# A change to a kernel

A Trainium2 kernel in raw Bass. Each change is traced through the code before it is run; then its result is given, and at the end why.

## The inputs

From the reference program:

~~~python
D_MODEL = 2048
BATCH = 1
SEQ = 256
DEPTH = 1
PLE_DIM = 256
A_HEADS = 16
A_KV_GROUPS = 4
A_REP = A_HEADS // A_KV_GROUPS
HEAD_DIM = 64
A_WIDTH = A_HEADS * HEAD_DIM
A_KV_WIDTH = A_KV_GROUPS * HEAD_DIM
CMP_LEN = 32
CMP_STRIDE = 16
CMP_RATIO = CMP_LEN // CMP_STRIDE
SEL_BLOCK = 64
SEL_TOP_N = 16
WINDOW = 512
Q_BLOCK = 128
FORCE_BONUS = 1000.0
B_WIDTH = D_MODEL // 2
B_GROUPS = 8
B_GROUP_DIM = B_WIDTH // B_GROUPS
B_CHUNK = 128
N_BRANCHES = 2
NEG = -1e30
EPS = 1e-6
IN_SPLITS = [A_WIDTH,
             6 * A_KV_WIDTH,
             3 * A_HEADS,
             A_WIDTH,
             2 * B_WIDTH,
             B_WIDTH,
             N_BRANCHES * D_MODEL]
IN_WIDTH = int(sum(IN_SPLITS))
SPLIT_IDX = [int(c) for c in np.cumsum(IN_SPLITS)[:-1]]
DEPTH_2 = 2
N_META = 16
GRID_W = 64
EPS_2 = 1e-5
N_EVEN = (DEPTH_2 + 1) // 2
N_ODD = DEPTH_2 // 2
SSD_HEAD_DIM = 64
SSD_WIDTH = D_MODEL
SSD_HEADS = SSD_WIDTH // SSD_HEAD_DIM
SSD_GROUPS = 8
SSD_STATE = 128
def setup_inputs(seed=0):
    out = dict(first_inputs(seed))
    for name, value in second_inputs(seed + 1).items():
        if name != "x":
            out[name + "_2"] = value
    return out
def setup_inputs(seed=0):
    import zlib
    import numpy as np
    out = dict(_drawn_inputs(seed))
    spreads = {}
    factors = {'cmp_pe_k': 8.0,
     'cmp_w1_k': 3.673,
     'cmp_w2_k': 3.627,
     'cmp_pe_v': 5.703,
     'ln_v_g': 7.526,
     'ln_v_b': 8.0,
     'sgu_b': 4.974,
     'e_norm_g_2': 3.155,
     'e_conv_b_2': 3.18,
     'e_ssd_norm_g_2': 4.87,
     'e_dw_b_2': 7.323,
     'e_ln_g_2': 8.0,
     'e_ln_b_2': 8.0,
     'o_norm_g_2': 8.0,
     'o_rpb_2': 8.0,
     'final_norm_g_2': 22.166,
     'e_D_2': 37.911}
    for name, (base, spread) in spreads.items():
        noise = np.random.default_rng([zlib.crc32(name.encode()), seed]).standard_normal(out[name].shape)
        drawn = base * np.exp(spread * noise) if base else spread * noise
        out[name] = __import__('jax').numpy.asarray(drawn.astype(out[name].dtype))
    for name, factor in factors.items():
        out[name] = (out[name] * factor).astype(out[name].dtype)
    return out
~~~

## The kernel

This version passes the check below. Parts that the changes do not touch are left out, as marked.

~~~python
from contextlib import ExitStack
import concourse.bass as bass
from concourse import mybir
F = mybir.dt.float32
R = mybir.dt.float32r
ALU = mybir.AluOpType
ACT = mybir.ActivationFunctionType
AX = mybir.AxisListType
ds = bass.ds
P = 128
D = 2048
DT = D // P
S1 = 256
META = 16
T2 = S1 + META
HD = 64
NEG = -1e30
UNITS = 32
HEADS, GROUPS = 16, 4
CMP_LEN, CMP_STRIDE = 32, 16
NC = S1 // CMP_STRIDE - 1
# ... lines 22 to 26 left out
SH, SG, SN = 32, 8, 128
# ... lines 28 to 42 left out
R_CW = R_DW + K31
# ... lines 44 to 48 left out
SEED = 3
# ... lines 50 to 57 left out
        self.name, self.its, self.chunks, self.pairs, self.c0, self.p0 = name, its, chunks, pairs, c0, p0
# ... lines 59 to 88 left out
class Steps:
    def __init__(self, eng, sem):
        self.eng, self.sem, self.n = eng, sem, 0
    def do(self, ins):
        ins.then_inc(self.sem, 1)
        self.n += 1
    def sync(self, back=0):
        self.eng.wait_ge(self.sem, self.n - back)
def build(nc, A, out):
    with ExitStack() as ctx:
# ... lines 99 to 101 left out
        def S(name):
            if name not in sems:
                sems[name] = ctx.enter_context(nc.semaphore(name))
            return sems[name]
# ... lines 106 to 110 left out
        RES = sb("residual", [P, DT, T2])
        PC = sb("param_cols", [P, DT, NROW])
        ident = sb("ident", [P, P])
# ... lines 114 to 121 left out
        small = sb("small", [P, 64])
# ... lines 123 to 125 left out
        ps = ctx.enter_context(nc.psum_tensor("ps", [P, 8, 512], F))
        def ar(off, *dims):
            n = 1
            for d in dims:
                n *= d
            assert off + n <= AN, (off, dims)
            v = arena[:, off:off + n]
            if len(dims) == 1:
                return v
            names = "abcd"[:len(dims)]
            kw = {names[i]: dims[i] for i in range(len(dims))}
            return v.rearrange(f"p ({' '.join(names)}) -> p {' '.join(names)}", **kw)
        SQX = ar(16724, 2, 4, T2)
# ... lines 139 to 142 left out
        KX = ar(6144, 4, S1)
# ... lines 144 to 151 left out
        KB = ar(18900, 2, NC, CMP_LEN)
# ... lines 153 to 157 left out
        KCD = ar(17376, GROUPS, NC)
# ... lines 159 to 183 left out
        GU = ar(0, DT, T2)
# ... lines 185 to 188 left out
        ROWS = ar(q, 2, 2, 2, T2)
        TRI = ar(q, 2, 3, T2)
        q += 2176
        SEG = ar(q, 2, 1088)
# ... lines 193 to 205 left out
        alog = ar(15240 + 192 * 7, 2 * SH)
        dtb = ar(15240 + 192 * 7 + 64, 2 * SH)
        CF = ar(13056 + 4352, 2, T2)
        TMP = ar(16724, 2, 2, T2)
        CS = ar(20080, T2)
        KT = ar(0, DT, T2)
# ... lines 212 to 222 stand in the diff
        XF = ar(4352, DT, S1)
        tab_dram = nc.dram_tensor("rpb_table", [SH, 7, P], F, kind="Internal").ap()
        bias_dram = nc.dram_tensor("bias_by_column", [SH, GRID, 7, GRID], F, kind="Internal").ap()
        cum_dram = nc.dram_tensor("cum_rows", [2 * SH, T2], F, kind="Internal").ap()
        W_in = A["w_in"][0].rearrange("(t p) n -> p t n", p=P)
        W_ein = A["e_w_in_2"][0].rearrange("(t p) n -> p t n", p=P)
# ... lines 229 to 249 left out
        acc_free = S("acc_free")
        src_ready, mh_ready, ml_ready = S("src_ready"), S("mh_ready"), S("ml_ready")
# ... lines 252 to 267 left out
        def load_chunk(sp_eng, s, i, dst, src):
# ... lines 269 to 271 left out
            sp_eng.dma_start(dst, src).then_inc(landed[c % RING], 16)
        def load_stream(sp_eng, name, between=None):
# ... lines 274 to 276 left out
            for i in range(s.chunks):
                r = row + 8 * (i % per)
                at = col + 256 * (i // per)
# ... lines 280 to 282 left out
        def split_hi(act, c, n):
# ... lines 284 to 290 left out
            nc.scalar.activation(half_view(whi[c % 2], c, n), half_view(raw[c % RING], c, n), ACT.Copy).then_inc(hi_ready, 1)
# ... lines 292 to 319 left out
        def multiply(pe, s, i, n, NT, off=0, tile0=0, need=None):
# ... lines 321 to 324 left out
            if n == 0 and i % cpp == 0 and s.p0 + j >= 2:
                pe.wait_ge(acc_free, s.p0 + j - 1)
# ... lines 327 to 347 left out
        def natural(pe, name, toks, n):
            s = ST[name]
            c = s.c0
            pe.wait_ge(acc_free, s.p0 - 1)
# ... lines 352 to 365 left out
        def split_op_act(act, name, src, hi, per, free_at=0, only=None):
# ... lines 367 to 369 left out
            for g in range(n) if only is None else [only]:
                act.wait_ge(src_ready, g0 + g + 1)
                nc.scalar.activation(hi(g), src(g), ACT.Copy).then_inc(mh_ready, 1)
# ... lines 373 to 391 left out
        def norm_pe(pe, name, NT, bank=4):
# ... lines 393 to 399 left out
        def norm_dve(dve, v, name, NT, eps, bank=4, width=D):
            e = NORM[name]
            for g in range(4):
                dve.wait_ge(norm_sq, 4 * e + g + 1)
                nc.vector.tensor_tensor(SQX[:, g % 2, 0:2, 0:NT], SQX[:, g % 2, 0:2, 0:NT], SQX[:, g % 2, 2:4, 0:NT],
                                        ALU.add).then_inc(norm_half, 1)
            dve.wait_ge(norm_sqfree, 4 * e + 4)
            nc.vector.tensor_scalar(ms[:, 0:NT], ps[:, bank, 0:NT], 1.0 / width, eps, ALU.mult,
                                    ALU.add).then_inc(norm_ms, 1)
# ... lines 409 to 411 left out
        def apply_dve(dve, v, name, src, row, NT, off=0, dst=None):
            g0, _ = SPL[name]
            at = (lambda g: SQX[:, g % 2, :, 0:NT]) if dst is None else dst
            for g in range(5):
                if g < 4:
                    if g >= 2 and dst is None:
                        dve.wait_ge(ml_ready, g0 + g - 1)
                    for t in range(4):
                        ins = nc.vector.scalar_tensor_tensor(
                            out=at(g)[:, t, :], in0=src(g)[:, t, :], scalar=PC[:, 4 * g + t, row:row + 1],
                            in1=rstd[:, 0:NT], op0=ALU.mult, op1=ALU.mult)
                    ins.then_inc(src_ready, 1)
# ... lines 424 to 427 left out
        def _(sp_eng):
# ... lines 429 to 442 left out
            for n in ("kvc", "qa", "qb", "kvs"):
                load_stream(sp_eng, n)
            s = ST["gate"]
            load_chunk(sp_eng, s, 0, raw[s.c0 % RING][:, 0:DT * 48].rearrange("p (t n) -> p t n", t=DT),
                       W_in[:, :, C_GATE:C_ZA])
            for n in ("kvw", "zuz", "merge"):
                load_stream(sp_eng, n)
            s = ST["ple"]
            for i in range(2):
                load_chunk(sp_eng, s, i, raw[(s.c0 + i) % RING][:, :].rearrange("p (t n) -> p t n", t=2),
                           W_ple[:, :, 1024 * i:1024 * i + 1024])
            for n in ("upa", "upb", "out1", "pgate", "gv"):
                load_stream(sp_eng, n)
            s = ST["dt"]
            load_chunk(sp_eng, s, 0, raw[s.c0 % RING][:, 0:DT * 64].rearrange("p (t n) -> p t n", t=DT),
                       W_ein[:, :, E_DT:E_ZB])
            for n in ("gg", "xs", "bc"):
                load_stream(sp_eng, n)
            sp_eng.wait_ge(S("cum_rows_ready"), 2)
            for d in range(2):
                nc.sync.dma_start(cum_dram[d * SH:(d + 1) * SH, :], CF[0:SH, d, :]).then_inc(S("cum_stored"), 16)
            sp_eng.wait_ge(S("cum_stored"), 32)
            sp_eng.wait_ge(S("tri_free"), 1)
            def load_rows(G):
                for hp in range(2):
                    sp_eng.wait_ge(S("rows_used"), G * 4 + (2 * hp - 2 + SEED))
                    src = bass.AP(cum_dram.tensor, G * (4 * T2) + hp * 2 * T2,
                                  [[0, P], [SH * T2, 2], [T2, 2], [1, T2]])
                    nc.sync.dma_start(ROWS[:, hp], src).then_inc(S(f"rows_landed_{hp}"), 16)
            load_stream(sp_eng, "zb2", between=lambda i: load_rows(i // 2) if i % 2 else None)
# ... lines 473 to 494 stand in the diff
                load_chunk(sp_eng, s, i, wide[(s.c0 + i) % RING], W_oin[:, r:r + 8, at:at + 256])
                bias_after(i)
            load_stream(sp_eng, "z3", between=lambda i: bias_after(s.chunks + i))
            load_stream(sp_eng, "o3")
            for part in range(4):
                cols = slice(512 * part, 512 * part + 512)
                sp_eng.wait_ge(S("out_ready"), 2 * part + 2)
                nc.sync.dma_start(out[0].rearrange("(t p) n -> p t n", p=P)[:, :, cols], onat[:, :, cols]) \
                    .then_inc(S("out_stored"), 16)
            sp_eng.wait_ge(S("out_stored"), 4 * 16)
        @block.gpsimd
        def _(pool):
# ... lines 507 to 517 left out
            diag(ident, ALU.is_equal, 1)
            diag(triF, ALU.is_ge, 1)
            diag(triB, ALU.is_ge, -1)
            for h in range(HEADS):
                sl = 2.0 ** (-8.0 * (h + 1) / HEADS)
                nc.gpsimd.memset(slopes[:, h:h + 1], sl)
                ins = nc.gpsimd.memset(nslopes[:, h:h + 1], -sl)
            ins.then_inc(S("slopes_ready"), 1)
            def zero_w1(j):
# ... lines 527 to 529 left out
                pool.sem_inc(S("w1_zeroed"), 1)
# ... lines 531 to 563 left out
            pool.sem_inc(S("masks_ready"), 1)
# ... lines 565 to 578 left out
            g.do(nc.gpsimd.memset(BIAS, 0.0))
# ... lines 580 to 582 left out
                m = MW[GRID * half:GRID * (half + 1), :]
                g.do(nc.gpsimd.affine_select(out=m[:, 0:48], in_=m[:, 0:48], compare_op=ALU.is_ge, fill=NEG, base=8,
                                             pattern=[[1, 48]], channel_multiplier=-1))
                g.sync()
                g.do(nc.gpsimd.affine_select(out=m[:, 16:64], in_=m[:, 16:64], compare_op=ALU.is_ge, fill=NEG,
                                             base=7 - 16, pattern=[[-1, 48]], channel_multiplier=1))
# ... lines 589 to 596 stand in the diff
                ins.then_inc(S("bias_ready"), 1)
            side("o3")
        @block.scalar
        def _(act):
            a = Steps(act, S("act_step"))
            def side(name, evac=None, **kw):
# ... lines 603 to 608 left out
            def copy_to(dst, fn, NT, scale=1.0):
                def evac(j, par):
                    nc.scalar.activation(tiles(dst, j), ps[:, pairof(par), 0:NT], fn,
                                         scale=scale).then_inc(acc_free, 1)
                return evac
            def via_tmp(fn, name, NT):
                def evac(j, par):
                    if TMPC[name] + j >= 2:
                        act.wait_ge(S("tmp_used"), TMPC[name] + j - 1)
                    nc.scalar.activation(TMP[:, par, :, 0:NT], ps[:, pairof(par), 0:NT], fn).then_inc(acc_free, 1)
                return evac
            for half in range(2):
                src = bass.AP(A["e_D_2"].tensor, half, [[0, HD], [2, DT]])
                nc.scalar.dma_start(Dcol[HD * half:HD * (half + 1), :], src, allow_slow_non_contiguous=True).then_inc(S("d_landed"), 16)
            halves(act, "act", 0)
            halves(act, "act", 1)
            def load_w1(j):
                act.wait_ge(S("w1_zeroed"), j + 1)
                nm = "kv"[j]
                for half in range(2):
# ... lines 629 to 631 left out
                    nc.scalar.dma_start(W2[j][o, HD * half:HD * (half + 1)], A[f"cmp_w2_{nm}"][0]).then_inc(S(f"w1_landed_{nm}"), 16)
# ... lines 633 to 653 left out
            nc.scalar.activation(gates[:, :, :], ps[:, 2 * (ST["gate"].p0 % 2), 0:96].rearrange("p (a n) -> p a n", a=2),
                                 ACT.Sigmoid).then_inc(acc_free, 1)
            act.wait_ge(S("masks_ready"), 1)
            act.wait_ge(S("vcn_ready"), 1)
            for h in range(HEADS):
                r = NC * (h % 8)
                nc.scalar.dma_start(VCB[r:r + NC, h // 8, (h % 8) * HD:(h % 8 + 1) * HD],
                                    VCN[0:NC, (h // 4) * HD:(h // 4 + 1) * HD]).then_inc(S("vcb_landed"), 16)
            act.wait_ge(S("cmp_shifted"), 1)
            nc.scalar.activation(Pc, Pc, ACT.Exp).then_inc(S("cmp_exp"), 1)
            def kvw_extra(i):
                if i == 2:
                    act.wait_ge(S("pct_psum"), 1)
                    nc.scalar.activation(PcT[0:120], ps[0:120, 6, :].rearrange("p (a b n) -> p a b n", a=2, b=2),
                                         ACT.Copy).then_inc(S("pct_ready"), 1)
            side("kvw", copy_to(qkvT[:, 16:20], ACT.Copy, S1), extra=kvw_extra)
            for i in range(4):
                act.wait_ge(S("oc_psum"), i + 1)
                nc.scalar.activation(ON[:, i // 2, 512 * (i % 2):512 * (i % 2) + 512], ps[:, 4 + i, :],
                                     ACT.Copy).then_inc(S("oc_ready"), 1)
            zu = ST["zuz"]
            def zuz_to(j):
# ... lines 676 to 678 left out
                nc.scalar.activation(dst, ps[:, pairof((zu.p0 + j) % 2), 0:S1], ACT.Copy).then_inc(acc_free, 1)
            def attn_exp(U):
# ... lines 681 to 684 left out
                nc.scalar.activation(Eb[:, b, 0:P], SCb[:, b, 0:P], ACT.Exp, bias=small[:, 2 * b:2 * b + 1],
                                     accum_out=small[:, 8 + 2 * b:9 + 2 * b])
                nc.scalar.activation(Eb[:, b, P:384], SCb[:, b, P:384], ACT.Exp, bias=small[:, 2 * b + 1:2 * b + 2],
                                     accum_out=small[:, 9 + 2 * b:10 + 2 * b]).then_inc(S("a_exp"), 1)
            split_hi(act, zu.c0 + 2, 0)
            for U in range(UNITS):
# ... lines 691 to 700 left out
                nc.scalar.activation(PTb[:, U % 2, :], ps[:, 6, 0:384], ACT.Copy).then_inc(S("a_pt"), 1)
# ... lines 702 to 705 left out
            act.wait_ge(acc_free, ST["merge"].p0)
            mg = ST["merge"]
            for m in range(mg.chunks):
# ... lines 709 to 712 left out
                if m % 2 == 1:
# ... lines 714 to 716 left out
                    nc.scalar.activation(dst, ps[:, pairof((mg.p0 + j) % 2), 0:S1],
                                         ACT.Copy if j < 8 else ACT.Sigmoid).then_inc(acc_free, 1)
# ... lines 719 to 734 left out
                if m == 9:
                    for i in range(4):
                        act.wait_ge(S("vn_psum"), i + 1)
                        nc.scalar.activation(VN[:, i // 2, 4 * (i % 2):4 * (i % 2) + 4, :],
                                             ps[:, 4 + i, :].rearrange("p (a n) -> p a n", a=4), ACT.Copy).then_inc(S("vn_ready"), 1)
# ... lines 740 to 744 left out
            for i in range(2):
                for j in range(4 * i, 4 * i + 4):
                    act.wait_ge(S("ple_psum"), j + 1)
                    nc.scalar.activation(PLEb[:, 2 * j:2 * j + 2, :], ps[:, pairof((s.p0 + j) % 2), 0:S1], ACT.Copy).then_inc(acc_free, 1)
# ... lines 749 to 768 left out
            def pgate(j, par):
                nc.scalar.activation(tiles(G2, j), ps[:, pairof(par), 0:S1], ACT.Sigmoid).then_inc(acc_free, 1)
# ... lines 771 to 784 left out
            nc.scalar.activation(sp[1], sp[1], ACT.Exp, scale=-1.0).then_inc(S("sp_exp"), 1)
            nc.scalar.activation(alog, alog, ACT.Exp).then_inc(S("sp_exp"), 1)
            side("gg", via_tmp(ACT.Sigmoid, "gg", T2))
            side("xs")
            act.wait_ge(acc_free, ST["bc"].p0)
# ... lines 790 to 793 left out
            act.wait_ge(acc_free, ST["zb2"].p0)
# ... lines 795 to 799 left out
            def zb2_to(G):
                def evac(par):
                    dst = ZB2.rearrange("p (h i) n -> p i h n", h=2)[:, ds(G + 0, 1)].rearrange("p a h n -> p (a h) n")
                    nc.scalar.activation(dst, ps[:, pairof(par), 0:T2], ACT.Copy).then_inc(acc_free, 1)
                return evac
            for it in range(SG // 2):
                for gg in range(2):
                    G = 2 * it + gg
                    nc.scalar.activation(BS, XBC[:, ds(G + 16, 1), :].rearrange("p a n -> p (a n)"), ACT.Copy)
                    nc.scalar.activation(CS, XBC[:, ds(G + 24, 1), :].rearrange("p a n -> p (a n)"), ACT.Copy)
                    nc.scalar.activation(XST, XS[:, ds(G * 2 + 0, 2), :], ACT.Copy).then_inc(S("staged"), 1)
# ... lines 811 to 814 left out
                    act.sem_inc(S("xnat_ready"), 1)
                    for h in range(4):
                        act.wait_ge(S("seg_ready"), G * 4 + (h + 1))
                        nc.scalar.activation(SEG[:, h % 2, 0:800], SEG[:, h % 2, 0:800], ACT.Exp)
                        nc.scalar.activation(SEG[0:META, h % 2, 800:1088], SEG[0:META, h % 2, 800:1088], ACT.Exp).then_inc(S("seg_exp"), 1)
# ... lines 820 to 824 left out
            act.wait_ge(acc_free, ST["z2"].p0)
            nc.scalar.activation(ZB2, ZB2, ACT.Silu).then_inc(S("zb2_silu"), 1)
            act.wait_ge(S("y_used"), 2 * SG + SEED)
# ... lines 828 to 840 left out
            def cf_steps(i):
# ... lines 842 to 849 left out
                if 8 <= i < 12:
                    act.wait_ge(S("cf_scaled"), i - 7)
                    for t in range(4 * i - 32, 4 * i - 28):
                        ins = nc.scalar.activation(GU[:, t, :], GU[:, t, :], ACT.Silu, bias=PC[:, t, R_LNB:R_LNB + 1])
                    ins.then_inc(S("cf_silu"), 1)
# ... lines 855 to 865 left out
            def vo_copies(tq):
                for kt in range(3):
                    i = 3 * tq + kt
                    act.wait_ge(S("vo_psum"), i + 1)
                    n = P if kt < 2 else META
                    nc.scalar.activation(VO[0:n, kt, 512 * tq:512 * tq + 512], ps[0:n, 4 + i % 4, :],
                                         ACT.Copy).then_inc(S("vo_ready"), 1)
            side("v", copy_to(KT, ACT.Copy, T2), extra=lambda i: vo_copies(i // 4 - 1) if i in (4, 8, 12) else None)
            kq, z3 = ST["kq"], ST["z3"]
            def odd_evac(j):
                if j < kq.pairs:
                    pair_wait(act, kq, j)
                    par = (kq.p0 + j) % 2
                    if j % 2 == 0:
                        nc.scalar.activation(tiles(KT, j // 2), ps[:, pairof(par), 0:T2], ACT.Copy).then_inc(acc_free, 1)
                    else:
                        nc.scalar.activation(tiles(QO, j // 2), ps[:, pairof(par), 0:S1], ACT.Copy, scale=HD ** -0.5).then_inc(acc_free, 1)
                else:
                    j -= kq.pairs
# ... lines 885 to 902 stand in the diff
                if i == 0:
                    vo_copies(3)
                if i % 2 == 0 and i >= 2:
                    odd_evac(i // 2 - 1)
                if 0 <= i - 5 < SH:
                    soft_exp(i - 5)
                if i >= 6:
                    pt_copies(i - 6)
                split_hi(act, kq.c0 + i + 2, 0)
            split_hi(act, kq.c0 + SH + 7, 1)
            odd_evac(SH // 2 + 2)
            for i in range(SH + 6, SH + 16):
                if i == SH + 15:
                    for gq in range(2):
                        split_op_act(act, "o3", op(QO, S1), op(MH, S1), 4, z3.end - 1, only=gq)
                halves(act, "act", kq.c0 + i + 2)
                if i % 2 == 1:
                    odd_evac(i // 2)
                if i == SH + 10:
                    for j in range(3):
                        z = tiles(KT[:, :, 0:S1], j)
                        nc.scalar.activation(z, z, ACT.Silu).then_inc(S("z3_silu"), 1)
            for gq in range(2, 4):
                split_op_act(act, "o3", op(QO, S1), op(MH, S1), 4, z3.end, only=gq)
# ... lines 927 to 930 left out
        def _(dve):
# ... lines 932 to 942 left out
            for n in ("n_acc", "rows_used"):
                dve.sem_inc(S(n), SEED)
# ... lines 945 to 958 left out
            def blocks(j):
# ... lines 960 to 962 left out
                for half in range(2):
                    src = qkvT[:, 8 + 2 * j + half, :]
                    win = bass.AP(src.tensor, src.offset, [src.ap[0], [CMP_STRIDE, NC], [1, CMP_LEN]])
                    ins = V.tensor_tensor(KB[:, half], win, peT[:, j:j + 1, :].to_broadcast([P, NC, CMP_LEN]), ALU.add)
                ins.then_inc(S("kb_ready"), 1)
            side("kvc")
            dve.wait_ge(acc_free, ST["qa"].p0)
# ... lines 970 to 974 left out
            for gg in range(GROUPS):
                o = HD * (gg % 2)
                for half in range(2):
                    ins = V.tensor_scalar(KCD[HD * half:HD * (half + 1), gg, :],
                                          ps[o:o + HD, 5, NC * (gg // 2):NC * (gg // 2 + 1)], 1.0, None, ALU.mult)
            ins.then_inc(S("kcd_ready"), 1)
# ... lines 981 to 996 left out
            def swap_halves(br, t):
                src = qkvT[:, 12 + 4 * br + t, :]
                V.tensor_copy(KX[0:HD, 2 * br + t, :], src[HD:P])
                V.tensor_copy(KX[HD:P, 2 * br + t, :], src[0:HD]).then_inc(S("kx_ready"), 1)
            kw = ST["kvw"]
            for i in range(kw.chunks):
                halves(dve, "dve", kw.c0 + i + 2)
                if i == 0:
# ... lines 1005 to 1010 left out
                    dve.wait_ge(acc_free, ST["kvw"].p0)
# ... lines 1012 to 1018 left out
            dve.wait_ge(acc_free, ST["zuz"].p0)
# ... lines 1020 to 1024 left out
            def attn_soft(U):
# ... lines 1026 to 1029 left out
                V.scalar_tensor_tensor(out=SCb[:, b, :], in0=DM, scalar=nslopes[:, h:h + 1], in1=ps[:, 4 + b, 0:384],
                                       op0=ALU.mult, op1=ALU.add).then_inc(S("a_biased"), 1)
                dve.wait_ge(S("a_biased"), U + 1)
                V.tensor_reduce(small[:, 2 * b:2 * b + 1], SCb[:, b, 0:P], AX.X, ALU.max, negate=True)
                V.tensor_reduce(small[:, 2 * b + 1:2 * b + 2], SCb[:, b, P:384], AX.X, ALU.max, negate=True).then_inc(S("a_negmax"), 1)
            def attn_acc(U):
# ... lines 1036 to 1048 left out
                for qb in range(2):
                    o = ON[:, qb, HD * h:HD * h + HD]
                    ins = V.scalar_tensor_tensor(out=o, in0=ps[:, 7, HD * qb:HD * qb + HD],
# ... lines 1052 to 1142 left out
            def add_res(NT, off=0, name=None):
                def evac(j, par):
                    r = RES[:, tl(j), off:off + NT]
                    ins = V.tensor_tensor(r, r, ps[:, pairof(par), 0:NT], ALU.add).then_inc(acc_free, 1)
# ... lines 1147 to 1171 left out
            for t in range(DT):
                ins = V.scalar_tensor_tensor(out=RES[:, t, META:T2], in0=RES[:, t, META:T2], scalar=PC[:, t, R_FINAL:R_FINAL + 1],
# ... lines 1174 to 1232 left out
            def conv31(tile, part):
                x = GU[:, tile, :]
                acc = [ps[:, 6, 0:T2], ps[:, 7, 0:T2]]
# ... lines 1236 to 1272 left out
            def conv5(name, half):
                def evac(j, par):
# ... lines 1275 to 1280 left out
                    for tap in (0, 1, 3, 4):
                        d = tap - 2
                        lo, hi = max(0, -d), T2 - max(0, d)
                        for k in range(2):
                            last = tap == 4 and k == 1
                            v.sync(0 if last else 1)
                            ins = V.scalar_tensor_tensor(out=o[k][:, lo:hi], in0=x[k][:, lo + d:hi + d], scalar=col(k, R_CW + 2 * tap + half),
                                                         in1=o[k][:, lo:hi], op0=ALU.mult, op1=ALU.add)
                            if last:
                                ins.then_inc(acc_free, 1)
# ... lines 1291 to 1298 left out
            dve.sem_inc(S("tri_free"), 1)
            side("bc", conv5("bc", 1), extra=conv_tile(8))
            v.sync()
            dve.sem_inc(S("conv_banks_free"), 1)
            dve.wait_ge(acc_free, ST["zb2"].p0)
            v.sync()
            dve.wait_ge(S("d_landed"), 32)
            def seg(G, h):
                b, hp = h % 2, h // 2
                dve.wait_ge(S(f"rows_landed_{hp}"), G * 16 + 16)
                dve.wait_ge(S("y_psum"), G * 4 + (h - 1 + SEED))
                for i, (d, st, lo, hi, at) in enumerate(SSD_COLS):
                    n = P if st < 2 else META
                    ins = V.tensor_scalar(SEG[0:n, b, at:at + hi - lo], ROWS[0:n, hp, d, h % 2, lo:hi],
                                          cN[0:n, st, ds(G * 4 + (SH * d + h), 1)], 0.0, ALU.subtract, ALU.min)
                ins.then_inc(S("seg_ready"), 1)
            def weigh(G, h, cols=SSD_COLS):
                b = h % 2
                if cols[0] == SSD_COLS[0]:
                    dve.wait_ge(S("seg_exp"), G * 4 + (h + 1))
                    dve.sem_inc(S("rows_used"), 1)
                for i, (d, st, lo, hi, at) in enumerate(cols):
                    n = P if st < 2 else META
                    sg = SEG[0:n, b, at:at + hi - lo]
                    ins = V.scalar_tensor_tensor(out=sg, in0=sg, scalar=dtN[0:n, st, ds(G * 4 + (SH * d + h), 1)],
                                                 in1=CBM[0:n, at:at + hi - lo], op0=ALU.mult, op1=ALU.mult)
                if cols[-1] == SSD_COLS[-1]:
                    ins.then_inc(S("w_ready"), 1)
            def y_tile(G, k):
                dve.wait_ge(S("y_psum"), G * 4 + (2 * k + 2 + SEED))
                t = ds(G * 2 + k, 1)
                xt = XS[:, t, :].rearrange("p a n -> p (a n)")
                V.scalar_tensor_tensor(out=xt, in0=xt, scalar=Dcol[:, t], in1=ps[:, 4 + k, 0:T2],
                                       op0=ALU.mult, op1=ALU.add).then_inc(S("y_used"), 1)
            dve.wait_ge(S("xbc_ready"), 10)
            for it in range(SG // 2):
                for gg in range(2):
                    G = 2 * it + gg
# ... lines 1337 to 1364 left out
            dve.wait_ge(S("y_used"), 2 * SG + SEED)
# ... lines 1366 to 1368 left out
            dve.sem_inc(S("conv31_done"), 1)
# ... lines 1370 to 1372 left out
            def cf_half(g):
                dve.wait_ge(norm_sq, 4 * cf + g + 1)
                V.tensor_tensor(SQX[:, g % 2, 0:2, :], SQX[:, g % 2, 0:2, :], SQX[:, g % 2, 2:4, :],
                                ALU.add).then_inc(norm_half, 1)
            def cf_steps(i):
# ... lines 1378 to 1391 left out
                if i == 5:
                    dve.wait_ge(norm_sqfree, 4 * cf + 4)
                    V.tensor_scalar(ms[:, :], ps[:, 4, 0:T2], 1.0 / D, EPS2, ALU.mult, ALU.add).then_inc(norm_ms, 1)
                if i == 6:
                    dve.wait_ge(norm_rt, cf + 1)
                    v.do(V.reciprocal(rstd[:, :], rstd[:, :]))
                    v.sync()
                if 7 <= i < 11:
                    for t in range(4 * i - 28, 4 * i - 24):
                        ins = V.scalar_tensor_tensor(out=GU[:, t, :], in0=GU[:, t, :], scalar=PC[:, t, R_LNG:R_LNG + 1], in1=rstd[:, :],
                                                     op0=ALU.mult, op1=ALU.mult)
                    ins.then_inc(S("cf_scaled"), 1)
                if 9 <= i < 13:
# ... lines 1405 to 1409 left out
                    V.tensor_tensor(gu, gu, ZB2.rearrange("p (h i) n -> p i h n", h=2)[:, 2 * gq:2 * gq + 2], ALU.mult).then_inc(src_ready, 1)
# ... lines 1411 to 1415 left out
            for gq in range(2, 4):
                split_op_dve(dve, "yb", op(GU, T2), op(MH, T2), op(ML, T2), gq)
            side("ob", add_res(T2))
            dve.wait_ge(acc_free, ST["v"].p0)
            dve.sem_inc(S("even_done"), 8)
# ... lines 1421 to 1478 stand in the diff
            dve.wait_ge(acc_free, ST["o3"].p0 + 8)
            dve.sem_inc(S("odd_done"), 8)
            norm_dve(dve, v, "fin2", S1, EPS2)
            for t in range(DT):
                V.scalar_tensor_tensor(out=XF[:, t, :], in0=RES[:, t, META:T2], scalar=PC[:, t, R_FNORM:R_FNORM + 1],
# ... lines 1484 to 1488 left out
        def _(pe):
            T = nc.tensor
            pe.wait_ge(S("consts_ready"), 3)
            pe.wait_ge(S("x_landed"), 16)
            for i in range(8):
                if i >= 4:
                    pe.wait_ge(S("xT_copied"), i - 3)
                for k in range(2):
                    for tt in range(2):
                        mm = T.transpose(ps[:, 4 + i % 4, 256 * k + P * tt:256 * k + P * tt + P],
                                         xnat[:, tt, (2 * i + k) * P:(2 * i + k + 1) * P], ident[:, :])
                mm.then_inc(S("xT_psum"), 1)
            pe.wait_ge(S("params_landed"), 15 * 16)
            for i in range(4):
                pe.wait_ge(S("xT_copied"), 5 + i)
                for k in range(4):
                    mm = T.transpose(ps[:, 4 + i, NROW * k:NROW * (k + 1)], PR[0:NROW, (4 * i + k) * P:(4 * i + k + 1) * P],
                                     ident[0:NROW, 0:NROW])
# ... lines 1507 to 1520 left out
            T.matmul(ps[:, 5, 0:2 * NC], W2[0], hid.rearrange("p a n -> p (a n)"), start=True, stop=True).then_inc(S("kc_psum"), 1)
# ... lines 1522 to 1528 left out
            for qb in range(2):
                for h in range(HEADS):
                    o = HD * (h % 2)
                    at = (HEADS // 2 * qb + h // 2) * NC
# ... lines 1533 to 1554 left out
            pe.wait_ge(acc_free, zu.p0)
# ... lines 1556 to 1562 left out
            for n in ("y_psum", "n_scores", "n_pv", "n_ptpsum", "n_pt", "y_used"):
                pe.sem_inc(S(n), SEED)
            def a_scores(U):
                G, h, b = U // 8, 4 * (U // 8) + U % 8 // 2, U % 2
                o = HD * (h % 2)
                kt = qkvT[o:o + HD, 12 + 4 * b + G // 2, :] if G % 2 == h % 2 else KX[o:o + HD, 2 * b + G // 2, :]
# ... lines 1569 to 1579 left out
            for U in range(UNITS):
# ... lines 1581 to 1583 left out
                nxt, at = (zu, U + 1) if U + 1 < zu.chunks else (mg, 0)
# ... lines 1585 to 1654 left out
            for i in range(2):
# ... lines 1656 to 1658 left out
                for j in range(4):
                    pr = 4 * i + j
                    pe.wait_ge(acc_free, s.p0 + pr - 1)
# ... lines 1662 to 1671 left out
                    if j % 2 == 1:
                        pe.wait_ge(S("ple_psum"), pr + 1)
                        pe.sem_inc(half_done, 1)
# ... lines 1675 to 1698 left out
            for it in range(SG // 2):
                for gg in range(2):
                    G = 2 * it + gg
# ... lines 1702 to 1710 left out
                    pe.wait_ge(S("y_used"), G * 2 + SEED)
# ... lines 1712 to 1719 left out
                    for h in range(4):
# ... lines 1721 to 1724 left out
                        for i, (d, st, lo, hi, at) in enumerate(SSD_COLS):
                            n = P if st < 2 else META
                            mm = T.matmul(ps[o:o + HD, 4 + h // 2, lo:hi], XNAT[0:n, st, HD * h:HD * h + HD], SEG[0:n, h % 2, at:at + hi - lo],
# ... lines 1728 to 1732 left out
            for i in range(ST["oa"].chunks):
                stream_pe(pe, "oa", NT=T2, need="ya", lo=i, hi=i + 1)
                if i == 0:
                    pe.wait_ge(S("conv31_done"), 1)
                    T.matmul(ps[:, 5, 0:T2], ones[:, :], CSUM[:, :], start=True, stop=True).then_inc(S("cf_sum"), 1)
                for g in {2: (0, 1), 4: (2, 3)}.get(i, ()):
                    pe.wait_ge(norm_half, 4 * cf + g + 1)
                    for t in range(2):
                        mm = T.matmul(ps[:, 4, 0:T2], ones[:, :], SQX[:, g % 2, t, :], start=(g == 0 and t == 0), stop=(g == 3 and t == 1))
# ... lines 1742 to 1744 left out
            def v_transposes(tq):
                pe.wait_ge(acc_free, ST["v"].p0 + 2 * tq + 2)
                for kt in range(3):
                    i = 3 * tq + kt
                    n = P if kt < 2 else META
                    if i >= 4:
                        pe.wait_ge(S("vo_ready"), i - 3)
                    for k in range(4):
                        mm = T.transpose(ps[0:n, 4 + i % 4, P * k:P * k + P], KT[:, 4 * tq + k, P * kt:P * kt + n], ident[:, :])
                    mm.then_inc(S("vo_psum"), 1)
            for i in range(ST["v"].chunks):
                stream_pe(pe, "v", NT=T2, need="h3", lo=i, hi=i + 1)
# ... lines 1757 to 1790 stand in the diff
                if i >= kq.chunks:
                    multiply(pe, z3, i - kq.chunks, n, S1, off=META)
                elif i % 4 < 2:
# ... lines 1794 to 1806 stand in the diff
                odd_half(i, 0)
                if i == 0:
                    v_transposes(3)
                if 0 <= i - 6 < SH:
                    n_transposes(i - 6)
# ... lines 1812 to 1821 stand in the diff
                pe.wait_ge(S("xf_ready"), 4 * (i // 2) + 4)
                if i >= 4:
                    pe.wait_ge(S("out_ready"), i - 3)
                for k in range(4):
                    mm = T.transpose(ps[:, 4 + i % 4, P * k:P * k + P], XF[:, 4 * (i // 2) + k, P * (i % 2):P * (i % 2) + P], ident[:, :])
# ... lines 1827 to 1846 left out
~~~

## The check

Each version is built for the chip and then run in the instruction-level simulator with its race detector on. The run must end, and the outputs must be finite and agree with the reference within bounds. A version can fail by a data race, a semaphore race, a deadlock, NaN or inf, wrong values, a read of memory that it has not written, or a refusal by the build. The simulator fills memory that was never written with NaN and refuses most reads of bytes that still belong to an earlier tile.

## Change 1, to the kernel above

~~~diff
--- before.py
+++ after.py
@@ -212,11 +212,11 @@
         VO = ar(4352, 3, D)
         QO = ar(10496, DT, S1)
         q = 14592
-        BIAS = ar(q, 4, 2, T2)
-        SO = ar(q + 8 * T2, 2, 2, T2)
-        q += 12 * T2
-        PT1 = ar(q, 2, S1)
-        PT2 = ar(q + 512, S1)
+        BIAS = ar(q, 6, 2, T2)
+        SO = ar(q + 12 * T2, 2, 2, T2)
+        q += 16 * T2
+        PT1 = ar(q, 2, 2, P)
+        PT2 = ar(q + 512, 2, P)
         MW = ar(q + 768, GRID)
         TAB = ar(14592, 7, P)
         onat = ar(0, 2, D)
@@ -473,22 +473,18 @@
             for n in ("z2", "oa", "ob", "v"):
                 load_stream(sp_eng, n)
             def load_bias(H):
-                e = H % 4
-                if H >= 4:
-                    sp_eng.wait_ge(S("bias_used"), H - 3 + SEED)
-                else:
-                    sp_eng.wait_ge(S("bias_used"), SEED)
+                e = H % 6
+                sp_eng.wait_ge(S("bias_used"), max(0, 2 * (H // 2) - 4) + SEED)
                 for r in range(2):
                     row = KH - 1 - r
                     src = bass.AP(bias_dram.tensor, H * (GRID * 7 * GRID) + row * GRID,
                                   [[7 * GRID, GRID], [-2 * GRID, 2], [1, KH * GRID]])
                     nc.sync.dma_start(BIAS[GRID * r:GRID * (r + 1), e, :, META:T2], src).then_inc(S(f"bias_landed_{e}"), 16)
             def bias_after(i):
-                if i == 0:
-                    load_bias(0)
-                    load_bias(1)
-                elif 2 <= i - 7 < SH:
-                    load_bias(i - 7)
+                if i < 4:
+                    load_bias(i)
+                elif 4 <= i - 3 < SH:
+                    load_bias(i - 3)
             s = ST["kq"]
             for i in range(s.chunks):
                 r, at = 8 * (i % 2), 256 * (i // 4) + (D if i % 4 < 2 else 0)
@@ -589,8 +585,8 @@
             g.sync()
             pool.sem_inc(S("bias_used"), SEED)
             for H in range(SH):
-                e = H % 4
-                pool.wait_ge(S(f"bias_landed_{e}"), 32 * (H // 4) + 32)
+                e = H % 6
+                pool.wait_ge(S(f"bias_landed_{e}"), 32 * (H // 6) + 32)
                 for qt in range(2):
                     b = BIAS[:, e, qt, META:T2].rearrange("p (j c) -> p j c", j=KH)
                     ins = nc.gpsimd.tensor_tensor(b, b, MW.unsqueeze(1).to_broadcast([P, KH, GRID]), ALU.add)
@@ -885,18 +881,18 @@
                     pair_wait(act, z3, j)
                     nc.scalar.activation(tiles(KT[:, :, 0:S1], j), ps[:, pairof((z3.p0 + j) % 2), 0:S1],
                                          ACT.Copy if j < 3 else ACT.Silu).then_inc(acc_free, 1)
-            def soft_exp(H):
-                e = H % 2
-                act.wait_ge(S("n_negmax"), H + 1)
-                for qt in range(2):
-                    ins = nc.scalar.activation(SO[:, e, qt, :], SO[:, e, qt, :], ACT.Exp, bias=small[:, 16 + 2 * e + qt:17 + 2 * e + qt],
-                                               accum_out=small[:, 20 + 2 * e + qt:21 + 2 * e + qt])
+            def soft_exp(U):
+                b = U % 2
+                act.wait_ge(S("n_negmax"), U + 1)
+                for e in range(2):
+                    ins = nc.scalar.activation(SO[:, b, e, :], SO[:, b, e, :], ACT.Exp, bias=small[:, 16 + 2 * b + e:17 + 2 * b + e],
+                                               accum_out=small[:, 20 + 2 * b + e:21 + 2 * b + e])
                 ins.then_inc(S("n_exp"), 1)
-            def pt_copies(H):
-                act.wait_ge(S("n_ptpsum"), H + (1 + SEED))
-                act.wait_ge(S("n_pv"), H + SEED)
-                nc.scalar.activation(PT1, ps[:, 6, :].rearrange("p (a n) -> p a n", a=2), ACT.Copy)
-                nc.scalar.activation(PT2[0:META], ps[0:META, 7, 0:S1], ACT.Copy).then_inc(S("n_pt"), 1)
+            def pt_copies(U):
+                act.wait_ge(S("n_ptpsum"), U + (1 + SEED))
+                act.wait_ge(S("n_pv"), U + SEED)
+                nc.scalar.activation(PT1, ps[:, 6, :].rearrange("p (e a n) -> p e a n", e=2, a=2), ACT.Copy)
+                nc.scalar.activation(PT2[0:META], ps[0:META, 7, 0:S1].rearrange("p (e n) -> p e n", e=2), ACT.Copy).then_inc(S("n_pt"), 1)
             for i in range(SH + 6):
                 if i:
                     split_hi(act, kq.c0 + i + 1, 1)
@@ -1421,58 +1417,57 @@
             norm_dve(dve, v, "h3", T2, EPS2)
             apply_dve(dve, v, "h3", op(RES, T2), R_ONORM, T2)
             side("v")
-            def soft(H):
-                e = H % 2
-                dve.wait_ge(S("n_scores"), H + (1 + SEED))
-                dve.wait_ge(S("bias_ready"), H + 1)
-                dve.wait_ge(S("n_ptpsum"), H + (SEED - 1))
-                V.tensor_tensor(SO[:, e], BIAS[:, H % 4], ps[:, 4:6, 0:T2], ALU.add).then_inc(S("bias_used"), 1)
-                dve.wait_ge(S("bias_used"), H + (1 + SEED))
-                V.tensor_reduce(small[:, 16 + 2 * e:18 + 2 * e], SO[:, e], AX.X, ALU.max, negate=True).then_inc(S("n_negmax"), 1)
-            def acc(H):
-                e, G = H % 2, H // 2
-                dve.wait_ge(S("n_exp"), H + 1)
-                v.do(V.reciprocal(small[:, 24 + 2 * e:26 + 2 * e], small[:, 20 + 2 * e:22 + 2 * e]))
+            def soft(U):
+                G, qt, b = U // 2, U % 2, U % 2
+                dve.wait_ge(S("n_scores"), U + (1 + SEED))
+                dve.wait_ge(S("bias_ready"), 2 * G + 2)
+                dve.wait_ge(S("n_ptpsum"), U + (SEED - 1))
+                p = 2 * (G % 3)
+                V.tensor_tensor(SO[:, b], BIAS[:, p:p + 2, qt, :], ps[:, 4:6, 0:T2], ALU.add).then_inc(S("bias_used"), 1)
+                dve.wait_ge(S("bias_used"), U + (1 + SEED))
+                V.tensor_reduce(small[:, 16 + 2 * b:18 + 2 * b], SO[:, b], AX.X, ALU.max, negate=True).then_inc(S("n_negmax"), 1)
+            def normalise(U):
+                b = U % 2
+                dve.wait_ge(S("n_exp"), U + 1)
+                v.do(V.reciprocal(small[:, 24 + 2 * b:26 + 2 * b], small[:, 20 + 2 * b:22 + 2 * b]))
                 v.sync()
-                dve.wait_ge(S("n_pv"), H + (1 + SEED))
-                for qt in range(2):
-                    ins = V.tensor_scalar(QO[:, G, P * qt + HD * e:P * qt + HD * e + HD],
-                                          ps[:, 7, S1 + 128 * e + HD * qt:S1 + 128 * e + HD * qt + HD],
-                                          small[:, 24 + 2 * e + qt:25 + 2 * e + qt], None, ALU.mult)
-                    if qt == 0:
-                        v.do(ins)
-                ins.then_inc(S("n_acc"), 1)
+                for e in range(2):
+                    ins = V.tensor_scalar(SO[:, b, e, :], SO[:, b, e, :], small[:, 24 + 2 * b + e:25 + 2 * b + e], None, ALU.mult)
+                ins.then_inc(S("n_norm"), 1)
+            def take(U):
+                G, qt = U // 2, U % 2
+                dve.wait_ge(S("n_pv"), U + (1 + SEED))
+                V.tensor_copy(QO[:, G, P * qt:P * qt + P], ps[:, 7, S1 + P * qt:S1 + P * qt + P]).then_inc(S("n_acc"), 1)
             kq, z3 = ST["kq"], ST["z3"]
             for i in range(SH + 6):
                 if 0 <= i - 5 < SH:
                     soft(i - 5)
                 if i:
                     halves(dve, "dve", kq.c0 + i + 1)
+                if 0 <= i - 5 < SH:
+                    normalise(i - 5)
                 if i >= 6:
-                    acc(i - 6)
+                    take(i - 6)
             halves(dve, "dve", kq.c0 + SH + 7)
             def gate_o(i):
-                dve.wait_ge(S("oT3_psum"), i + 1)
                 if i < 3:
                     dve.wait_ge(S("z3_silu"), i + 1)
                 else:
                     dve.wait_ge(acc_free, z3.p0 + i + 1)
-                V.tensor_tensor(QO[:, 2 * i:2 * i + 2, :], KT[:, 2 * i:2 * i + 2, 0:S1], ps[:, 4 + i % 4, :].rearrange("p (a n) -> p a n", a=2),
-                                ALU.mult).then_inc(S("oT3_ready"), 1)
+                dve.wait_ge(S("n_acc"), min(4 * i + 4, SH) + SEED)
+                V.tensor_tensor(QO[:, 2 * i:2 * i + 2, :], KT[:, 2 * i:2 * i + 2, 0:S1], QO[:, 2 * i:2 * i + 2, :], ALU.mult).then_inc(S("o_gated"), 1)
+                if i % 2 == 1:
+                    dve.wait_ge(S("o_gated"), i + 1)
+                    dve.sem_inc(src_ready, 1)
             for i in range(SH + 6, SH + 16):
                 halves(dve, "dve", kq.c0 + i + 2)
                 for k in {12: (0, 1), 13: (2, 3), 14: (4, 5)}.get(i - SH, ()):
                     gate_o(k)
-                if i == SH + 13:
-                    dve.wait_ge(S("oT3_ready"), 4)
-                    dve.sem_inc(src_ready, 2)
                 if i == SH + 14:
                     for gq in range(2):
                         split_op_dve(dve, "o3", op(QO, S1), op(MH, S1), op(ML, S1), gq)
             for k in (6, 7):
                 gate_o(k)
-                dve.wait_ge(S("oT3_ready"), k + 1)
-                dve.sem_inc(src_ready, 1)
             for gq in range(2, 4):
                 split_op_dve(dve, "o3", op(QO, S1), op(MH, S1), op(ML, S1), gq)
             side("o3", add_res(S1, META))
@@ -1757,34 +1752,35 @@
                 if i in (4, 8, 12):
                     v_transposes(i // 4 - 1)
             kq, z3 = ST["kq"], ST["z3"]
-            def n_scores(H):
-                o, G = HD * (H % 2), H // 2
-                pe.wait_ge(acc_free, kq.p0 + 2 * (H // 4) + 2)
+            def n_scores(U):
+                G, qt = U // 2, U % 2
+                pe.wait_ge(acc_free, kq.p0 + 2 * (U // 4) + 2)
                 pe.wait_ge(S("vo_ready"), 12)
-                pe.wait_ge(S("bias_used"), H + SEED)
-                for qt in range(2):
-                    mm = T.matmul(ps[:, 4 + qt, 0:T2], QO[o:o + HD, G, P * qt:P * qt + P], KT[o:o + HD, G, :], start=True, stop=True)
+                pe.wait_ge(S("bias_used"), U + SEED)
+                for e in range(2):
+                    o = HD * e
+                    mm = T.matmul(ps[:, 4 + e, 0:T2], QO[o:o + HD, G, P * qt:P * qt + P], KT[o:o + HD, G, :], start=True, stop=True)
                 mm.then_inc(S("n_scores"), 1)
-            def n_transposes(H):
-                e = H % 2
-                pe.wait_ge(S("n_exp"), H + 1)
-                pe.wait_ge(S("n_pt"), H + SEED)
-                pe.wait_ge(S("n_acc"), H + SEED)
-                for qt in range(2):
+            def n_transposes(U):
+                b = U % 2
+                pe.wait_ge(S("n_norm"), U + 1)
+                pe.wait_ge(S("n_pt"), U + SEED)
+                pe.wait_ge(S("n_acc"), U + SEED)
+                for e in range(2):
                     for kt in range(3):
                         n = P if kt < 2 else META
-                        o = ps[0:n, 6, S1 * kt + P * qt:S1 * kt + P * qt + P] if kt < 2 else ps[0:n, 7, P * qt:P * qt + P]
-                        mm = T.transpose(o, SO[:, e, qt, P * kt:P * kt + n], ident[:, :])
+                        o = ps[0:n, 6, S1 * e + P * kt:S1 * e + P * kt + P] if kt < 2 else ps[0:n, 7, P * e:P * e + P]
+                        mm = T.transpose(o, SO[:, b, e, P * kt:P * kt + n], ident[:, :])
                 mm.then_inc(S("n_ptpsum"), 1)
-            def n_sums(H):
-                e = H % 2
-                pe.wait_ge(S("n_pt"), H + (1 + SEED))
-                for qt in range(2):
-                    for kt in range(3):
-                        n = P if kt < 2 else META
-                        w = PT1[:, kt, P * qt:P * qt + P] if kt < 2 else PT2[0:META, P * qt:P * qt + P]
-                        at = S1 + 128 * e + HD * qt
-                        mm = T.matmul(ps[:, 7, at:at + HD], w, VO[0:n, kt, HD * H:HD * H + HD],
+            def n_sums(U):
+                G, qt = U // 2, U % 2
+                pe.wait_ge(S("n_pt"), U + (1 + SEED))
+                for kt in range(3):
+                    n = P if kt < 2 else META
+                    for e in range(2):
+                        o, H = HD * e, 2 * G + e
+                        w = PT1[:, e, kt, :] if kt < 2 else PT2[0:META, e, :]
+                        mm = T.matmul(ps[o:o + HD, 7, S1 + P * qt:S1 + P * qt + P], VO[0:n, kt, HD * H:HD * H + HD], w,
                                       start=(kt == 0), stop=(kt == 2))
                 mm.then_inc(S("n_pv"), 1)
             def odd_half(i, n):
@@ -1794,13 +1790,6 @@
                     multiply(pe, kq, i, n, T2)
                 else:
                     multiply(pe, kq, i, n, S1, off=META)
-            def o_transposes(i):
-                if i >= 4:
-                    pe.wait_ge(S("oT3_ready"), i - 3)
-                for k in range(2):
-                    for qt in range(2):
-                        mm = T.transpose(ps[:, 4 + i % 4, 256 * k + P * qt:256 * k + P * qt + P], QO[:, 2 * i + k, P * qt:P * qt + P], ident[:, :])
-                mm.then_inc(S("oT3_psum"), 1)
             for i in range(SH + 16):
                 if 0 <= i - 5 < SH:
                     n_scores(i - 5)
@@ -1812,10 +1801,6 @@
                 odd_half(i, 1)
                 if 0 <= i - 6 < SH:
                     n_sums(i - 6)
-                for k in {11: (0, 1), 12: (2, 3), 13: (4, 5), 14: (6, 7)}.get(i - SH, ()):
-                    if k == 0:
-                        pe.wait_ge(S("n_acc"), SH + SEED)
-                    o_transposes(k)
             stream_pe(pe, "o3", NT=S1, need="o3")
             norm_pe(pe, "fin2", S1)
             for i in range(8):
~~~

### Trace

**Step 1. Inventory, in diff order.**
- Arena: `BIAS` goes from 4 to 6 slots, `SO` moves, `q` advances by 16*T2, `PT1` becomes [2,2,P], `PT2` [2,P], and `MW` moves with q.
- Sync: `e = H % 6`, a new `bias_used` threshold and a new `bias_after` schedule; `bias_landed_4/5` appear.
- Pool: slot H % 6, landed count over H // 6.
- ScalarE: `soft_exp` and `pt_copies` index a unit U (head pair G, query half qt); bank 6 and 7 views change.
- VectorE: `soft`, a new `normalise` (`n_norm`), `take` instead of `acc`, and `gate_o` reading QO in place (`o_gated`).
- TensorE: scores, transposes and sums per unit; `o_transposes` removed, with `oT3_psum` and `oT3_ready`.

**Step 2. Arena.** BIAS: 14592 + 6*544 = 17856. SO: 17856 to 18944. PT1: 18944 to 19456. PT2 ends at 19712, MW at 19776. `CS = ar(20080, T2)` already passes the assertion up to 20352, so the space exists. VO (4352 to 10496) and QO (10496 to 14592) are disjoint from these.

Does the longer `memset(BIAS, 0.0)` meet live SQX data (16724 to 18900)? It now touches SQX half 1 at 17812 to 17856. The old MW lay at 18624 to 18688, also in half 1, and old BIAS reached 16768 in half 0. Both halves thus had to be free before the pool's old writes. Lines 565 to 578 hold the pool's waits and are left out, as are 580 to 582 between memset and MW, so this rests on inference. Owners of 18900 to 19776 are partly unseen; the visible one, KB, is from the first layer.

**Step 3. Bias ring.** Load H replaces head H-6, whose pair is H//2-3 and whose last unit is 2*(H//2)-5. That is 2*(H//2)-4 completed softs, exactly the threshold minus SEED. H=6 waits 2+3: softs 0 and 1 used pair 0. H=31 waits 26+3: softs through 25, pair 12, heads 24 and 25, with slot 31%6 = 25%6 = 1. Landed counts: H=6 waits 64 on slot 0, H=31 waits 32*5+32 = 192, its sixth load. The earlier load of a slot has landed before the next is issued, because soft waits for `bias_ready`. The META columns stay zero from the memset of all six slots.

**Step 4. Are all heads loaded, and early enough?** Chunks 0 to 3 load heads 0 to 3, chunks 4 to 6 none, chunk 7 loads head 4, and call 34 loads head 31. Call 34 comes through `bias_after(s.chunks + i)` in z3. Soft U=0 runs in iteration 5 with heads 0 and 1 issued. Soft U=2G runs in iteration 2G+5 and needs head 2G+1, issued just after chunk 2G+4, which DVE has already halved. For U=30, head 31 follows chunk 34, and the iteration is 35. In reverse, head H's load delays chunk H+4 until soft 2*(H//2)-5, which runs in iteration 2*(H//2) ≤ H; iteration H needs chunks up to H+2 only. No cycle results.

**Step 5. Scores and soft.** U=0: head e reads QO and KT at partitions 64e, tile 0, into bank 4+e. The two row tiles start at 0 and 64; do they share a bank? No, banks 4 and 5 differ, which meets the PSUM page's warning on row tiles. `acc_free` at kq.p0 + 2*(U//4)+2 covers both tiles of G//2. PE's next scores wait `bias_used >= U+SEED`, so the previous banks were read. Soft adds BIAS[p:p+2, qt], with p = 2*(G%3) = (2G)%6: [P,2,272] against banks 4:6, one PSUM input only. U=31: G=15, p=0, and heads 30 and 31 are in slots 0 and 1. SO[b] is free because `n_ptpsum >= U+2` means transposes U-2 finished.

**Step 6. Exp and normalise.** `n_negmax` orders exp after the reduce. `n_exp >= U+1` orders reciprocal after both exps, and `v.sync()` lies between reciprocal and its use as a pointer scalar. This matters because VectorE order alone does not make that read safe. Exp U+2, which reuses small[20+2b], cannot start before soft U+2, later on DVE. Transposes read SO only after `n_norm >= U+1`, whose increment is on the last scaling instruction.

Can `normalise(i-5)` deadlock the queues? ACT reaches `soft_exp(i-5)` after `split_hi(i+1,1)` and an evacuation of chunks i-2 and i-1, which need PE through iteration i-1. DVE's `halves` for chunk i+1 already precede normalise. ACT's `pt_copies(i-6)` needs transposes i-6, which need normalise i-6 of DVE's previous iteration. Progress holds.

**Step 7. Transposes and copies.** Bank 6 address 256e+128kt matches the view `(e a n)`; bank 7 address 128e matches `(e n)`. PT1[:, e, kt] is therefore keys by queries. Transposes U wait `n_pt >= U+3` and `n_acc >= U+3`, meaning copies and take of U-1 are done, so neither reader shares bank 6 or 7 with PE. `pt_copies` waits for `n_pv`, freeing PT1 from sums U-1. Sums U wait `n_pt >= U+4`, and take U waits `n_pv >= U+4`. Bank 7 has one user at a time.

**Step 8. Sums with interleaved groups.** The order is kt=0,e=0; kt=0,e=1; kt=1 and so on. Does e=1's `start` clear e=0's bits? Outputs are ps[0:64] and ps[64:128]: quadrants 0 and 1 against 2 and 3. The zero region is bank × written quadrants, so the groups are independent. Clearing bits does not clear data. VO is [n,64] stationary and w [n,128] moving, giving [64,128]: feature by query, within one bank. K is 128, 128, 16, all starting at partition 0 in both operands. PT2 rows beyond 16 are never read.

**Step 9. Writing QO.** `take(U)` overwrites tile G, columns of qt, on all partitions. Both heads' scores for that half were in unit U, before n_pv; the other half reads other columns. The layout is already feature-major, so the removed transposes are not missed. KT tiles 0 and 1 are overwritten by z3 from iteration 34, while scores are at tile 14.

**Step 10. Gate.** Gate i needs QO tiles 2i and 2i+1, units to 4i+3, hence `n_acc >= 4i+4+SEED`: i=7 gives 35. KT comes through `z3_silu` or `acc_free`. `src_ready` rises after gates 1, 3, 5 and 7, once each group of four tiles is complete, total 4 as before. At iteration 46 gates 4 and 5 raise the third count before the split of groups 0 and 1, and ACT waits per group, so an early third count is harmless. Gates 6 and 7 follow the loop. Their last z3 evacuation is ACT iteration 47 and does not wait on them. No printed wait on `oT3_*` remains.

**Step 11. After the stage.** Norm `fin2` and the final transposes use banks 4 to 7. PE reaches them only through o3, whose operands DVE splits after take(31), so the removed PE wait on `n_acc` is replaced by that chain.

**Step 12. Weighing.** Every printed count, bank and layout agrees. The riskiest new access is the interleaved accumulation in bank 7, closed by `ps[o:o+HD, 7, ...]` with o = 0 or 64, which are separate quadrants. The remaining doubt is arena aliasing through unseen lines near 17812 and 18900 to 19776. The forecast is that it passes.

Verdict before the run: it passes the check (chance of passing: 86 in 100).

### Result

The version passed the check. It also gave the right result on a Trainium2 chip.

## Why change 1 passed

A near version failed with a data race:

~~~text
PsumBankConflict: PSUM bank conflict (core 0): PE WRITE(ps) and the earlier DVE READ(ps) both use PSUM bank 7, partitions 0-31, and nothing orders them: the earlier instruction is DVE instruction #2267 and engine PE is only synchronized with DVE instructions through #2266.
Prior Instruction I-8425 : DVE TensorCopy wait:S[n_pv]>=4 out=[dt.float32@arena_set+10496:[[20352, 128], [1, 128]]] in=[dt.float32@ps_set+3840:[[4096, 128], [1, 128]]]  update:S[n_acc]++1
[cut]
~~~

From that version to this one:

~~~diff
--- before.py
+++ after.py
@@ -1766,4 +1766,5 @@
                 pe.wait_ge(S("n_norm"), U + 1)
                 pe.wait_ge(S("n_pt"), U + SEED)
+                pe.wait_ge(S("n_acc"), U + SEED)
                 for e in range(2):
                     for kt in range(3):
@@ -1775,5 +1776,4 @@
                 G, qt = U // 2, U % 2
                 pe.wait_ge(S("n_pt"), U + (1 + SEED))
-                pe.wait_ge(S("n_acc"), U - 1 + SEED)
                 for kt in range(3):
                     n = P if kt < 2 else META
~~~

Bank 7 is the tightest place. Unit U's `n_transposes` writes its kt=2 blocks at `ps[0:n, 7, P * e:P * e + P]`, while `take(U-1)` reads `ps[:, 7, S1 + P * qt:S1 + P * qt + P]`. The columns differ but the bank is shared, and the PSUM page's rule, which the message also applies, is that order is needed per bank and quadrant.

`pe.wait_ge(S("n_acc"), U + SEED)` in `n_transposes` supplies it. `n_acc` starts at 3 and each `take` adds 1, so U=1 waits for 4, meaning `take(0)` is complete.

The near version lacked that line and waited in `n_sums` for `U - 1 + SEED`, which covers only takes through U-2 and comes after the transposes. Its message shows a DVE TensorCopy waiting `n_pv>=4` and reading offset 3840 = 7*512 + 256, which is `take(0)`. DVE runs `normalise(1)` just before `take(0)`, so `n_norm >= 2` synchronises PE through #2266 and not #2267. The PE write is not named; likely it is a bank 7 transpose of unit 1. `n_pt` and `n_norm` say nothing about that read.

Once `take(U-1)` is complete before the transposes, the later `n_sums(U)` writes on PE are covered as well.

The trace in hindsight. The forecast was right. Step 7 decided it: `n_acc >= U+3` before the transposes means `take(U-1)` is done, which is the order the near version lacked. Step 12 ranks the interleaved accumulation first; its separate quadrants hold as step 8 says, but the near version's run shows the bank handshake was the fragile part. Step 2 rested on left-out lines for the memset over 17812 to 17856 and the owners of 18900 to 19776; the pass settles that doubt for the simulator, and the chip run gave the right result. The message's row length 20352 agrees with step 2's bound.

To carry over. When a PSUM hand-off is re-indexed and one bank holds both transposed weights and results, check that the first PE write of the next unit into that bank, not just the matmuls into the same columns, waits for the last VectorE read.
